# A change to a kernel

A Trainium2 kernel in Tile. Each change is traced through the code before it is run; then its result is given, and at the end why.

## The inputs

From the reference program:

~~~python
D_MODEL = 1024
BATCH = 1
SEQ = 256
DEPTH = 1
N_HEADS = 8
HEAD_DIM = D_MODEL // (2 * N_HEADS)
V_DIM = 2 * HEAD_DIM
ATT_QK_WIDTH = N_HEADS * 2 * HEAD_DIM
ATT_V_WIDTH = N_HEADS * V_DIM
ROPE_DIM = HEAD_DIM // 4
ROPE_THETA = 500000.0
Q_BLOCK = 128
POOL_WINDOWS = (2, 4, 8, 16)
N_POOL_GROUPS = 4
POOL_GROUP_IN = 128
POOL_WIDTH = N_POOL_GROUPS * POOL_GROUP_IN
POOL_GROUP_OUT = D_MODEL // N_POOL_GROUPS
N_BRANCHES = 2
D_FF = 4 * D_MODEL
IN_WIDTH = 2 * ATT_QK_WIDTH + ATT_V_WIDTH + POOL_WIDTH + N_BRANCHES * D_MODEL
RMS_EPS = 1e-6
MEM_LEN = 256
HEAD_DIM_2 = 64
NSA_HEADS = D_MODEL // 128
NSA_KV_HEADS = NSA_HEADS // 4
NSA_GROUP = NSA_HEADS // NSA_KV_HEADS
NSA_WIDTH = NSA_HEADS * HEAD_DIM_2
NSA_KV_WIDTH = NSA_KV_HEADS * HEAD_DIM_2
CMP_BLOCK = 32
CMP_STRIDE = 16
CMP_HIDDEN = 2 * HEAD_DIM_2
SLC_BLOCK = 64
N_SELECT = 8
WINDOW = 256
NSA_QBLOCK = SLC_BLOCK
GLA_HEADS = 4
GLA_DK = 64
GLA_DV = 128
GLA_KEY_WIDTH = GLA_HEADS * GLA_DK
GLA_GATE_RANK = 16
def setup_inputs(seed=0):
    out = dict(first_inputs(seed))
    for name, value in second_inputs(seed + 1).items():
        if name != "x":
            out[name + "_2"] = value
    return out
def setup_inputs(seed=0):
    import zlib
    import numpy as np
    out = dict(_drawn_inputs(seed))
    spreads = {}
    factors = {'lam_k1': 3.466,
     'lam_q2': 3.657,
     'subln_g': 5.096,
     'norm_mlp_g': 2.691,
     'ln_mix_g_2': 3.661,
     'nsa_gate_b_2': 5.892,
     'cmp_pos_k_2': 8.0,
     'gla_b_alpha_2': 3.26,
     'gla_norm_g_2': 8.0,
     'ln_x_g_2': 8.0,
     'ln_mem_g_2': 8.0,
     'ln_ffn_g_2': 13.692,
     'conv_b_2': 18.196,
     'ln_final_g_2': 7.948,
     'cmp_pos_v_2': 3.666}
    for name, (base, spread) in spreads.items():
        noise = np.random.default_rng([zlib.crc32(name.encode()), seed]).standard_normal(out[name].shape)
        drawn = base * np.exp(spread * noise) if base else spread * noise
        out[name] = __import__('jax').numpy.asarray(drawn.astype(out[name].dtype))
    for name, factor in factors.items():
        out[name] = (out[name] * factor).astype(out[name].dtype)
    return out
~~~

## The kernel

This version passes the check below. Parts that the changes do not touch are left out, as marked.

~~~python
import math
from contextlib import ExitStack, contextmanager
import numpy as np
import concourse.bass as bass
import concourse.tile as tile
from concourse import mybir
F32 = mybir.dt.float32
F32R = mybir.dt.float32r
I32 = mybir.dt.int32
AF = mybir.ActivationFunctionType
OP = mybir.AluOpType
AX = mybir.AxisListType
PSUM = bass.MemoryType.PSUM
P = 128
S = 256
D = 1024
NT = 2
EPS = 1e-6
NEG = -1e30
LAM_INIT = 0.8 - 0.6 * math.exp(-0.3 * 0)
CH = 1024
def constants():
# ... lines 23 to 41 left out
    same = (p[:, None] // 64) == (p[None, :] // 64)
# ... lines 43 to 63 left out
CONSTS = constants()
GROUPS = (("invf",), ("band",),
          ("alibi", "slopes", "qtab", "cmpbias0", "cmpbias1", "cmprow", "glatri", "tri16", "rem16", "chunk16", "sel", "blk"), ("causal",))
BLOBS = [np.concatenate([CONSTS[n] for n in g], 1) for g in GROUPS]
def body(tc, I, C, out, dbg=None):
    nc = tc.nc
    V, A, G, PE, SP = nc.vector, nc.scalar, nc.gpsimd, nc.tensor, nc.sync
    es = ExitStack()
    def pool(stack, name, bufs=1, **kw):
        return stack.enter_context(tc.tile_pool(name=name, bufs=bufs, **kw))
    def later(n):
        return tc.high_priority(offset=-n)
    def dump(name, ap):
        if dbg is not None and name in dbg:
            SP.dma_start(dbg[name], ap)
# ... lines 79 to 87 left out
    mmp = pool(es, "mm", 2, space=PSUM)
    tpp = pool(es, "tp", 2, space=PSUM)
    def bcast_dram(src, n, off=0):
        return bass.AP(tensor=src.tensor, offset=src.offset + off, ap=[[0, P], [1, n]])
    cst = {}
    def load_consts(gi, pl, eng):
        names, blob = GROUPS[gi], BLOBS[gi]
        t = pl.tile([P, blob.shape[1]], F32, name=f"cst{gi}")
        eng.dma_start(t, C[gi])
        o = 0
        for n in names:
            w = CONSTS[n].shape[1]
            cst[n] = t[:, o:o + w]
            o += w
    x = xp.tile([P, NT, D], F32, name="x")
    xsrc = I["x"][0].rearrange("(t p) d -> p t d", p=P)
    neghalf = consts.tile([P, 8], F32, name="neghalf")
    V.memset(neghalf, -0.5)
    ones = consts.tile([P, P], F32, name="ones")
    G.memset(ones, 1.0)
    warm = consts.tile([P, 8], F32, name="warm")
    A.activation(warm, neghalf, AF.Sin)
    gnames = ("norm_attn_g", "norm_mlp_g", "final_norm_g", "ln_mix_g_2", "ln_x_g_2", "ln_mem_g_2", "ln_ffn_g_2")
    def load_gain(t, nm, eng=A):
        src = I[nm] if len(I[nm].shape) == 2 else I[nm].rearrange("(o n) -> o n", o=1)
        eng.dma_start(t, src.rearrange("o (k p) -> (o k) p", p=P))
    gin0 = consts.tile([8, P], F32, name="gin0")
# ... lines 115 to 117 left out
    ident = consts.tile([P, P], F32, name="ident")
    G.affine_select(ident, ones, [[1, P]], OP.is_equal, 0.0, base=0, channel_multiplier=-1)
    def gain(src, n=D, eng=G):
        t = gbcp.tile([P, D], F32, name="gain")
        eng.dma_start(t[:, :n], bcast_dram(src, n))
        return t
    def gains_T(gin, n):
        tp = tpp.tile([P, 4, P], F32, name="tp")
        PE.transpose(tp[:, 0, 0:n], gin, ident[0:n, 0:n])
        g = consts.tile([P, n], F32, name=f"gT{n}")
        ins = V.tensor_copy(g, tp[:, 0, 0:n]).ins
        return g, ins
    gate = []
    def split(hi, lo, src, sub=V):
        ia = A.activation(hi, src, AF.Copy)
        iv = sub.tensor_tensor(lo, src, hi.bitcast(F32), op=OP.subtract)
        return ia.ins, iv.ins
    def wchunk_fine(w, nk, n):
        raw = rawp.tile([P, CH], F32, name="raw")
        hi = hip.tile([P, CH], F32R, name="whi")
        lo = lop.tile([P, CH], F32R, name="wlo")
        for k in range(nk):
            SP.dma_start(raw[:, k * n:(k + 1) * n], w[k * P:(k + 1) * P, :])
        def at(k):
            sl = slice(k * n, (k + 1) * n)
            return split(hi[:, sl], lo[:, sl], raw[:, sl], V)
        return (hi.rearrange("p (k n) -> p k n", n=n), lo.rearrange("p (k n) -> p k n", n=n)), at
    def wchunk(srcs, nk, n, made=None):
        raw = rawp.tile([P, CH], F32, name="raw")
# ... lines 147 to 154 left out
        hi = hip.tile([P, CH], F32R, name="whi")
        lo = lop.tile([P, CH], F32R, name="wlo")
        with behind(gate):
            ends = split(hi[:, :nk * n], lo[:, :nk * n], raw[:, :nk * n])
        if made is not None:
            made.append(ends)
        return (hi[:, :nk * n].rearrange("p (k n) -> p k n", n=n),
                lo[:, :nk * n].rearrange("p (k n) -> p k n", n=n))
    def mm3(ps, sh, sl, mh, ml, start, stop):
        PE.matmul(ps, sh, mh, start=start, stop=False)
        PE.matmul(ps, sh, ml, start=False, stop=False)
        PE.matmul(ps, sl, mh, start=False, stop=stop)
    def mm_both(ps, sh, sl, both, start, stop):
        if start:
            PE.matmul(ps, sh, both, start=True, stop=False)
        PE.matmul(ps[:, 1, :], sl, both[:, 0, :], start=False, stop=False)
        if not start:
            PE.matmul(ps, sh, both, start=False, stop=stop)
    def join(dst, ps, scale=None):
        j = junkp.tile([P, S], F32, name="half", bufs=2)
        A.activation(j, ps[:, 1, :], AF.Copy, scale=1.0 if scale is None else scale)
        if scale is None:
            V.tensor_tensor(dst, ps[:, 0, :], j, op=OP.add)
        else:
            V.scalar_tensor_tensor(dst, ps[:, 0, :], scale, j, op0=OP.mult, op1=OP.add)
    def act_pair(slot):
        both = acts.tile([P, 8, 2, S], F32R, name=f"act{slot}")
        return both[:, :, 0, :], both[:, :, 1, :], both
    def rstd_of(ss, n, dim, r=None):
        if r is None:
            r = small.tile([P, 8], F32, name="rstd")
        if dim == 1:
            G.tensor_scalar(r[:, :n], ss[:, :n], EPS, None, op0=OP.add)
        else:
            G.tensor_scalar(r[:, :n], ss[:, :n], 1.0 / dim, EPS, op0=OP.mult, op1=OP.add)
        G.tensor_tensor(r[:, :n], r[:, :n], neghalf[:, :n], op=OP.pow)
        return r
    def mean_sq(src):
        ss = small.tile([P, 8], F32, name="ss")
        j = junkp.tile([P, D], F32, name="junk")
        A.activation(j, src, AF.Square, scale=D ** -0.5, accum_out=ss[:, 0:1])
        return ss
    def keep(nm):
        return consts.tile([P, 1], F32, name=nm)
    def rstd_row(src, nm):
        return rstd_of(mean_sq(src), 1, 1, keep(nm))
    def scaled(r, c, nm):
        o = keep(nm)
        G.tensor_scalar(o, r, c, None, op0=OP.mult)
        return o
    @contextmanager
    def behind(inss):
        with ExitStack() as st:
            for i in inss or ():
                st.enter_context(tc.issue_after(i))
            yield
    def gain_prod(src, g, t, b):
        ps = tpp.tile([P, 4, P], F32, name="tp")
        for j in range(4):
            PE.transpose(ps[:, j, :], src[:, (4 * b + j) * P:(4 * b + j + 1) * P], ident)
        p = junkp.tile([P, 4, P], F32, name="prod", bufs=2)
        i = V.tensor_tensor(p, ps, g[:, 4 * b:4 * b + 4, None].to_broadcast([P, 4, P]), op=OP.mult)
        return p, i.ins
    def gain_split(p, hl, t, k):
        h, l = (a[:, k:k + 2, t * P:(t + 1) * P] for a in hl[:2])
        return split(h, l, p[:, k % 4:k % 4 + 2, :])
    def gain_T(src, g, hl, t, halves=(0, 1)):
        for b in halves:
            p, _ = gain_prod(src, g, t, b)
            for k in (4 * b, 4 * b + 2):
                ends = gain_split(p, hl, t, k)
        return ends
    def rows_bc(pl, rs):
        ps = tpp.tile([P, 4, P], F32, name="tp")
        for t in range(NT):
            dg = junkp.tile([P, P], F32, name="diag", bufs=2)
            V.tensor_scalar(dg, ident, rs[t], None, op0=OP.mult)
            PE.matmul(ps[:, t, :], ones, dg, start=True, stop=True)
        o = pl.tile([P, S], F32, name="rbc")
        A.activation(o, ps[:, 0:2, :].rearrange("p t c -> p (t c)"), AF.Copy)
        return o
    def split_T(src, kts, hi, lo, t, scale=None):
        for b in range(0, kts, 4):
            n = min(4, kts - b)
            ps = tpp.tile([P, 4, P], F32, name="tp")
            for j in range(n):
                PE.transpose(ps[:, j, :], src[:, (b + j) * P:(b + j + 1) * P], ident)
            h = hi[:, b:b + n, t * P:(t + 1) * P]
            l = lo[:, b:b + n, t * P:(t + 1) * P]
            A.activation(h, ps[:, :n, :], AF.Copy, scale=1.0 if scale is None else scale)
            if scale is None:
                V.tensor_tensor(l, ps[:, :n, :], h.bitcast(F32), op=OP.subtract)
            else:
                V.scalar_tensor_tensor(l, ps[:, :n, :], scale, h.bitcast(F32), op0=OP.mult, op1=OP.subtract)
    def linB(hl, kts, srcs, n, evac, by_token=False, pre=(), banks=None, pairs=False):
        h, l = hl[:2]
        per = max(1, CH // n)
        ch = list(pre)
        for k0 in range(len(ch) * per, kts, per):
            nk = min(per, kts - k0)
            rows = (lambda ap: ap[:, :, k0:k0 + nk, :]) if pairs else (lambda ap: ap[k0 * P:(k0 + nk) * P, :])
            ch.append((k0, nk, wchunk([(rows(ap), off) for ap, off in srcs], nk, n)))
        bp, bn = banks or (mmp, "mm")
        ps = [bp.tile([P, 512], F32, name=bn) for _ in range(NT)]
        if by_token:
            order = [(c, t) for t in range(NT) for c in ch]
        else:
            order = [(c, t) for c in ch for t in range(NT)]
        for (k0, nk, (wh, wl)), t in order:
            sl = slice(t * P, (t + 1) * P)
            for j in range(nk):
                k = k0 + j
                mm3(ps[t][:, :n], h[:, k, sl], l[:, k, sl], wh[:, j, :], wl[:, j, :], k == 0, k == kts - 1)
            if k0 + nk == kts:
                evac(t, ps[t])
    def linA(hl, kts, w, ev):
        both = hl[2]
        per = CH // 256
        ch = [wchunk([(w[k0 * P:(k0 + per) * P, :], 0)], per, 256) for k0 in range(0, kts, per)]
        for m in range(2):
            ps = mmp.tile([P, 2, S], F32, name="mm") if m == 0 else tpp.tile([P, 4, P], F32, name="tp").rearrange(
                "p (a b) c -> p a (b c)", a=2)
            for k in range(kts):
                sl = slice(m * P, (m + 1) * P)
                wh, wl = ch[k // per]
                j = k % per
                mm_both(ps, wh[:, j, sl], wl[:, j, sl], both[:, k], k == 0, k == kts - 1)
            ev(ps, m, True)
    def first_pair(hl, ws, evs, ends, rows):
        both = hl[2]
        per = CH // 256
        chs = [[], []]
        for k0 in range(0, 8, per):
            for w, ch in zip(ws, chs):
                if len(chs[0]) + len(chs[1]) == 3:
                    gate[:] = ends
                ch.append(wchunk([(w[k0 * P:(k0 + per) * P, :], 0)], per, 256))
        pss = [[(mmp, php)[i].tile([P, 512], F32, name=("mm", "ph")[i]).rearrange("p (a c) -> p a c", a=2) for _ in range(2)] for i in range(2)]
        for c in range(2):
            if c == 1 and rows is not None:
                rows()
            for ch, ps, ev in zip(chs, pss, evs):
                wh, wl = ch[c]
                for m in range(2):
                    sl = slice(m * P, (m + 1) * P)
                    for j in range(per):
                        k = c * per + j
                        mm_both(ps[m], wh[:, j, sl], wl[:, j, sl], both[:, k], k == 0, k == 7)
                    if c == 1:
                        ev(ps[m], m, False)
    def mm_out(acc, hl_of, wh, wl, j, t, start, stop):
        zh, zl = hl_of
        for n in range(2):
            sl = slice(n * 512, (n + 1) * 512)
            PE.matmul(acc[t, n], zh, wh[:, j, sl], start=start, stop=False)
            PE.matmul(acc[t, n], zh, wl[:, j, sl], start=False, stop=False)
        for n in range(2):
            sl = slice(n * 512, (n + 1) * 512)
            PE.matmul(acc[t, n], zl, wh[:, j, sl], start=False, stop=stop)
    def add_res(acc, t, n, r=None):
        xa = x[:, t, n * 512:(n + 1) * 512]
        if r is None:
            V.tensor_tensor(xa, acc[t, n], xa, op=OP.add)
        else:
            V.scalar_tensor_tensor(xa, acc[t, n], r, xa, op0=OP.mult, op1=OP.add)
    def accs(pl):
        return {(t, n): pl.tile([P, 512], F32, name="ph") for t in range(NT) for n in range(2)}
    def last_rows(acc, parts, t, add, after=None, first=False):
        for n in range(2):
            sl = slice(n * 512, (n + 1) * 512)
            for i, (zh, zl, wh, wl) in enumerate(parts):
                if n == 1 and after is not None and i == len(parts) - 1:
                    after(t, 0)
                mm3(acc[t, n], zh, zl, wh[:, 0, sl], wl[:, 0, sl], first and i == 0, i == len(parts) - 1)
            add(acc, t, n)
        if after is not None:
            return after(t, 1)
    def out_proj(hl, kts, w, accp, after, add=add_res):
        h, l = hl[:2]
        acc = accs(accp)
        ch = [wchunk([(w[k * P:(k + 1) * P, :], 0)], 1, D) for k in range(kts)]
        k0 = kts - 4
        for k in range(k0):
            for t in range(NT):
                sl = slice(t * P, (t + 1) * P)
                mm_out(acc, (h[:, k, sl], l[:, k, sl]), *ch[k], 0, t, k == 0, False)
        held = []
        for n in range(2):
            ns = slice(n * 512, (n + 1) * 512)
            for t in range(NT):
                sl = slice(t * P, (t + 1) * P)
                for k in range(k0, kts):
                    if k == kts - 1 and held:
                        after(*held.pop())
# ... lines 349 to 352 left out
        return after(*held.pop())
    w_in = I["w_in"][0]
    hT = act_pair("a")
    g0T, ins = gains_T(gin0, 8)
    wk0 = w_in[:, D:D + 512]
    pre, pre_split = wchunk_fine(wk0, 2, 512)
    pre = [(0, 2, pre)]
    SP.dma_start(x[:, 1, :], xsrc[:, 1, :])
    def more(k0):
        made = []
        pre.append((k0, 2, wchunk([(wk0[k0 * P:(k0 + 2) * P, :], 0)], 2, 512, made)))
        return made[0]
    last = {}
    def queue(f, *a):
        with behind(last.values()):
            ends = f(*a)
        last.update((i.engine, i) for i in ends)
    prods = {}
    def products(t, b):
        prods[t, b], i = gain_prod(x[:, t, :], g0T, t, b)
        return [i]
    def prod_split(t, k):
        return gain_split(prods[t, k // 4], hT, t, k)
    queue(lambda: [ins])
    queue(products, 0, 0)
    queue(products, 0, 1)
    queue(prod_split, 0, 0)
    queue(pre_split, 0)
    queue(prod_split, 0, 2)
    queue(pre_split, 1)
    queue(prod_split, 0, 4)
    queue(prod_split, 0, 6)
    queue(products, 1, 0)
    queue(products, 1, 1)
    queue(prod_split, 1, 0)
    queue(prod_split, 1, 2)
    queue(more, 2)
    queue(prod_split, 1, 4)
    queue(prod_split, 1, 6)
    queue(more, 4)
    queue(more, 6)
    ends = list(last.values())
    r1 = []
    for t in range(NT):
        with behind(ends):
            r1.append(rstd_row(x[:, t, :], f"r1_{t}"))
    r1h = [scaled(r1[t], 0.5, f"r1h_{t}") for t in range(NT)]
    r1q = [scaled(r1[t], 0.125, f"r1q_{t}") for t in range(NT)]
    with ExitStack() as ph:
        b1 = pool(ph, "b1")
# ... lines 403 to 405 left out
        be = ph.enter_context(ExitStack())
        b1e = pool(be, "b1e")
        pos = b1.tile([P, NT], I32, name="pos")
        G.dma_start(pos, I["positions"].rearrange("o (t p) -> p (o t)", p=P))
        load_consts(0, b1, G)
        with behind(ends):
            posf = b1.tile([P, NT], F32, name="posf")
            V.tensor_copy(posf, pos)
            ang = b1.tile([P, 2, NT, 8], F32, name="ang")
            turn = b1.tile([P, 2, NT, 8], F32, name="turn")
            turni = b1.tile([P, NT, 8], I32, name="turni")
# ... lines 417 to 433 left out
            cs = b1.tile([P, NT, 16], F32, name="cs")
            sn = b1.tile([P, NT, 16], F32, name="sn")
            A.activation(sn[:, :, 8:16], turn[:, 0], AF.Sin)
            sin = A.activation(cs[:, :, 0:8], turn[:, 1], AF.Sin).ins
            V.tensor_scalar(sn[:, :, 0:8], sn[:, :, 8:16], -1.0, None, op0=OP.mult)
            V.tensor_copy(cs[:, :, 8:16], cs[:, :, 0:8])
        qT = b1.tile([P, 8, S], F32, name="qT")
        kT = b1.tile([P, 8, S], F32, name="kT")
        vs = b1.tile([P, NT, D], F32, name="v")
        def rope(t, v):
            g = v.rearrange("p (g d) -> p g d", d=64)
            ta = b1r.tile([P, 8, 16], F32, name="ropea")
            tb = b1r.tile([P, 8, 16], F32, name="ropeb")
            G.tensor_tensor(ta, g[:, :, 0:16], cs[:, t, None, :].to_broadcast([P, 8, 16]), op=OP.mult)
            G.tensor_tensor(tb[:, :, 0:8], g[:, :, 8:16], sn[:, t, None, 0:8].to_broadcast([P, 8, 8]), op=OP.mult)
            G.tensor_tensor(tb[:, :, 8:16], g[:, :, 0:8], sn[:, t, None, 8:16].to_broadcast([P, 8, 8]), op=OP.mult)
            G.tensor_tensor(g[:, :, 0:16], ta, tb, op=OP.add)
        evacs = []
        def qk_half(dst, base, sc, half, pre=(), banks=None):
            def ev(t, ps):
                v = b1r.tile([P, 512], F32, name="qk")
                evacs.append(A.activation(v, ps, AF.Identity, scale=sc[t]).ins)
                rope(t, v)
                with later(60):
                    tp = tpp.tile([P, 4, P], F32, name="tp")
                    for j in range(4):
                        PE.transpose(tp[:, j, :], v[:, j * P:(j + 1) * P], ident)
                V.tensor_copy(dst[:, 4 * half:4 * half + 4, t * P:(t + 1) * P], tp)
            linB(hT, 8, [(w_in[:, base + 512 * half:base + 512 * half + 512], 0)], 512, ev, pre=pre, banks=banks)
        qk_half(kT, D, r1, 0, pre)
        qk_half(qT, 0, r1q, 0, banks=(php, "sc"))
        ups = b1e.tile([P, NT, 512], F32, name="ups")
        def ev(t, ps):
            A.activation(ups[:, t, :], ps, AF.Identity, scale=r1[t])
        linB(hT, 8, [(w_in[:, 3 * D:3 * D + 512], 0)], 512, ev)
        with behind(evacs[1:2]):
            load_consts(1, b1e, A)
            load_consts(3, b1, A)
        gin = b1.tile([48, P], F32, name="gin")
        for i, nm in enumerate(gnames[1:]):
            load_gain(gin[8 * i:8 * i + 8, :], nm, G)
        wpool = rawp.tile([P, CH], F32, name="raw")
# ... lines 476 to 478 left out
        dT = b1e.tile([P, 4, S], F32, name="dT")
        band = cst["band"].rearrange("p (g c) -> p g c", g=4)
        for gp in range(2):
            ps = tpp.tile([P, 4, P], F32, name="tp")
            pv = ps.rearrange("p (a b) c -> p a (b c)", a=2)
            for i in range(2):
                g = 2 * gp + i
                u0, u1 = (ups[:, t, g * P:(g + 1) * P] for t in range(NT))
                PE.matmul(pv[:, i, 0:P], u0, band[:, g, 0:P], start=True, stop=True)
                PE.matmul(pv[:, i, P:S], u1, band[:, g, P + 16:], start=True, stop=False)
                PE.matmul(pv[:, i, P:P + 16], u0, band[:, g, P:P + 16], start=False, stop=True)
            V.tensor_copy(dT[:, 2 * gp:2 * gp + 2, :], pv)
        mrg = b1.tile([P, NT, D], F32, name="mrg")
        for t in range(NT):
            for n in range(2):
                ps = tpp.tile([P, 4, P], F32, name="tp")
                pv = ps.rearrange("p (a b) c -> p a (b c)", a=2)
                for i in range(2):
                    PE.matmul(pv[:, i, :], dT[:, 2 * n + i, t * P:(t + 1) * P], wpv[:, 2 * n + i, :], start=True, stop=True)
                sl = slice(n * 512, (n + 1) * 512)
                V.scalar_tensor_tensor(mrg[:, t, sl], ps.rearrange("p a b -> p (a b)"), 0.5, psbc[:, sl],
                                       op0=OP.mult, op1=OP.mult)
        be.close()
        b1l = pool(ph, "b1l", 2)
        lamv = b1.tile([P, 4, 64], F32, name="lamv")
        for i, nme in enumerate(("lam_q1", "lam_k1", "lam_q2", "lam_k2")):
            G.dma_start(lamv[:, i, :], bcast_dram(I[nme], 64))
        with behind(ends + [sin]):
            lams = b1.tile([P, 4], F32, name="lams")
            lamj = b1.tile([P, 64], F32, name="lamj")
# ... lines 509 to 512 left out
            neglam = b1.tile([P, 1], F32, name="neglam")
            V.scalar_tensor_tensor(neglam, lams[:, 3:4], -LAM_INIT, lams[:, 2:3], op0=OP.add, op1=OP.subtract)
        subg = b1.tile([P, P], F32, name="subg")
        G.dma_start(subg, bcast_dram(I["subln_g"], P))
        V.tensor_scalar(subg, subg, 0.5 * (1.0 - LAM_INIT), None, op0=OP.mult)
        def v_half(half):
            def ev(t, ps):
                A.activation(vs[:, t, half * 512:(half + 1) * 512], ps, AF.Identity, scale=r1[t])
            linB(hT, 8, [(w_in[:, 2 * D + 512 * half:2 * D + 512 * half + 512], 0)], 512, ev)
        def gates(g, use):
            def ev(t, ps):
                th = b1l.tile([P, 512], F32, name="th", bufs=4)
                A.activation(th, ps, AF.Tanh, scale=r1h[t])
                use(t, th)
            c0 = 3 * D + 512 + 512 * g
            linB(hT, 8, [(w_in[:, c0:c0 + 512], 0)], 512, ev)
        def attn_unit(t, h0, nh, obank):
            W = (t + 1) * P
            bank = [php.tile([P, 512], F32, name="sc") for _ in range(2)]
            mask = cst["causal"][:, S - W:S]
            sp = b1l.tile([P, 2, nh, W], F32, name="sp")
            st = small.tile([P, 2, 8], F32, name="nmax")
            sm = small.tile([P, 2, 8], F32, name="psum")
            bvs = [b[:, :nh * W].rearrange("p (h w) -> p h w", w=W) for b in bank]
            for i in range(nh):
                for c in range(2):
                    PE.matmul(bvs[c][:, i, :], qT[c * 64:(c + 1) * 64, h0 + i, t * P:(t + 1) * P],
                              kT[c * 64:(c + 1) * 64, h0 + i, 0:W], start=True, stop=True)
            for c in range(2):
                bv = bvs[c]
# ... lines 543 to 547 left out
            rs = small.tile([P, 2, 8], F32, name="rsum")
            V.reciprocal(rs[:, :, :nh], sm[:, :, :nh])
            cf = small.tile([P, 8], F32, name="coef")
# ... lines 551 to 554 left out
            tp = tpp.tile([P, 4, P], F32, name="tp")
            for i in range(nh):
                for kt in range(t + 1):
                    PE.transpose(tp[:, i * (t + 1) + kt, :], sp[:, 0, i, kt * P:(kt + 1) * P], ident)
            wT = b1l.tile([P, 4, P], F32, name="wT")
            V.tensor_copy(wT, tp)
# ... lines 561 to 567 left out
        def attn_quad(t, q):
            ob = opp.tile([P, 4, P], F32, name="o")
# ... lines 570 to 573 left out
            ss = small.tile([P, 8], F32, name="ss")
            junk = b1l.tile([P, P], F32, name="junk")
# ... lines 576 to 580 left out
            a = b1l.tile([P, 4, P], F32, name="a", bufs=4)
# ... lines 582 to 601 left out
        gT, _ = gains_T(gin, 48)
# ... lines 603 to 607 left out
            def pooled(t, th):
                V.scalar_tensor_tensor(mrg[:, t, sl], th, 1.0, mrg[:, t, sl], op0=OP.add, op1=OP.mult)
            def attended(t, th):
                av = aq[t, q].rearrange("p h d -> p (h d)")
                V.scalar_tensor_tensor(av, th, 1.0, av, op0=OP.add, op1=OP.mult)
                V.tensor_add(mrg[:, t, sl], mrg[:, t, sl], av)
                split_T(mrg[:, t, sl], 4, mT[0][:, 4 * q:4 * q + 4], mT[1][:, 4 * q:4 * q + 4], t)
# ... lines 615 to 618 left out
    with ExitStack() as ph:
# ... lines 620 to 624 left out
        def after(t, b):
            ends = gain_T(x[:, t, :], gcol["norm_mlp_g"], h2, t, (b,))
            if b:
                with behind(ends):
                    r = rstd_row(x[:, t, :], f"r2_{t}")
                    sq = keep(f"r2sq_{t}")
                    G.tensor_tensor(sq, r, r, op=OP.mult)
                    r2.append(sq)
            return ends
        ends = out_proj(mT, 8, I["w_out"][0], php, after)
        dump("x1", x)
        w_up, w_down = I["w_up"][0], I["w_down"][0]
        NB = 16
        zs = {}
        def relu2(b):
            z = {}
            def ev(ps, m, whole):
                if not z:
                    z["r"] = zp.tile([P, 2, S], F32, name="relu")
                    zs[b] = [zp.tile([P, 2, S], F32R, name=nm) for nm in ("zh", "zl")]
                join(z["r"][:, m, :], ps)
                if whole and m == 0:
                    return
                ms = slice(0 if whole else m, m + 1)
                r = z["r"][:, ms]
                zh, zl = (a[:, ms] for a in zs[b])
                V.scalar_tensor_tensor(r, r, 0.0, r, op0=OP.max, op1=OP.mult)
                A.activation(zh, r, AF.Copy)
                V.tensor_tensor(zl, r, zh.bitcast(F32), op=OP.subtract)
            return ev
        def up_w(b):
            return w_up[:, b * 256:(b + 1) * 256]
        def down_w(b):
            return [wchunk([(w_down[b * 256 + j * P:b * 256 + (j + 1) * P, :], 0)], 1, D) for j in range(2)]
        def rows(b, ws, t):
            return [(zs[b][0][:, j, t * P:(t + 1) * P], zs[b][1][:, j, t * P:(t + 1) * P], *ws[j]) for j in range(2)]
        hT = act_pair("b")
        rr, rx = [], []
        def after(t, b):
# ... lines 664 to 670 left out
            sq = small.tile([P, 1], F32, name="rsq")
# ... lines 672 to 695 left out
    with ExitStack() as ph:
# ... lines 697 to 700 left out
        w1b = acts.tile([P, 2, 16, P], F32, name="acta")
# ... lines 702 to 705 left out
        kv1 = b2.tile([P, NT, 512], F32, name="kv1")
        def ev(t, ps):
            A.activation(kv1[:, t, :], ps, AF.Identity, scale=rr[t])
        linB(hT, 8, [(w2[:, 512:1024], 0)], 512, ev, by_token=True)
        qT = b2.tile([P, 4, S], F32, name="qT2")
        def ev(t, ps):
            qs = junkp.tile([P, 4, 2, 64], F32, name="prod", bufs=2)
            A.activation(qs.rearrange("p g k d -> p k g d"),
                         ps.rearrange("p (k g d) -> p k g d", k=2, g=4), AF.Identity, scale=rrq[t])
            tp = tpp.tile([P, 4, P], F32, name="tp")
            for g in range(4):
                PE.transpose(tp[:, g, :], qs[:, g].rearrange("p k d -> p (k d)"), ident)
            V.tensor_tensor(qT[:, :, t * P:(t + 1) * P], tp, cst["qtab"][:, :, None].to_broadcast([P, 4, P]), op=OP.mult)
        linB(hT, 8, [(w2[:, 0:512], 0)], 512, ev, banks=(php, "ph"))
        kv2 = b2.tile([P, NT, 296], F32, name="kv2")
        def ev(t, ps):
            A.activation(kv2[:, t, :], ps[:, :296], AF.Identity, scale=rr[t])
        linB(hT, 8, [(w2[:, 1024:1304], 0), (w2[:, 2840:2856], 280)], 296, ev)
        ksT = b2.tile([P, S], F32, name="ksT")
        kwT = b2.tile([P, S], F32, name="kwT")
        tp = tpp.tile([P, 4, P], F32, name="tp")
# ... lines 727 to 731 left out
        gb = b2.tile([P, 24], F32, name="gb")
        G.dma_start(gb, bcast_dram(I["nsa_gate_b_2"], 24))
        gt = b2.tile([P, NT, 24], F32, name="gt")
# ... lines 735 to 740 left out
        sps = php.tile([P, 2, 2, P], F32, name="ph")
# ... lines 742 to 748 left out
        posin = b2.tile([32, P], F32, name="posin")
        for a, nm in enumerate(("cmp_pos_k_2", "cmp_pos_v_2")):
            G.dma_start(posin[16 * a:16 * a + 16, :], I[nm][0].rearrange("(m r) d -> m (r d)", r=2))
        tp = tpp.tile([P, 4, P], F32, name="tp")
        PE.transpose(tp[:, 0, 0:32], posin, ident[0:32, 0:32])
        posT = b2.tile([P, 32], F32, name="posT")
        V.tensor_copy(posT, tp[:, 0, 0:32])
        hps = php.tile([P, P], F32, name="ph")
        cm = []
        for a in range(2):
            ab = []
            for half in range(2):
                c = b2r.tile([P, 8, 2, 16], F32, name=f"cmp{a}{half}", bufs=1)
# ... lines 762 to 777 left out
        hsb = b2.tile([P, P], F32, name="hsb")
        A.activation(hsb, hps, AF.Copy)
        tp = tpp.tile([P, 4, P], F32, name="tp")
        PE.transpose(tp[:, 0, :], hsb, ident)
        hz, hx, hy = (b2.tile([P, 64], F32, name=nm) for nm in ("hz", "hx", "hy"))
# ... lines 783 to 789 left out
        hd = b2.tile([P, 2, 2, 16], F32, name="hid")
# ... lines 791 to 794 left out
        w2c = b2.tile([P, 2, 64], F32, name="w2c")
        for a, nm in enumerate(("cmp_w2_k_2", "cmp_w2_v_2")):
            G.dma_start(w2c[:, a, :], I[nm][0])
        tp = tpp.tile([P, 4, P], F32, name="tp")
        for kvh in range(2):
            PE.matmul(tp[kvh * 64:(kvh + 1) * 64, 0, 0:16], w2c[:, 0, :], hid[0][:, kvh, :], start=True, stop=True)
        kcT = b2.tile([P, 2, 16], F32, name="kcT")
# ... lines 802 to 805 left out
        hrep = b2.tile([P, 2, 4, 16], F32, name="hrep")
        V.tensor_copy(hrep, hid[1][:, :, None, :].to_broadcast([P, 2, 4, 16]))
        tp = tpp.tile([P, 4, P], F32, name="tp")
        PE.matmul(tp[:, 0, 0:64], hrep.rearrange("p k g n -> p (k g n)"), w2c[:, 1, :], start=True, stop=True)
        vbd = b2.tile([P, 8, 64], F32, name="vbd")
        V.tensor_tensor(vbd, tp[:, 0, None, 0:64].to_broadcast([P, 8, 64]),
                        cst["blk"][:, :, None].to_broadcast([P, 8, 64]), op=OP.mult)
        pTs = b2.tile([P, 2, NT, 2, 4, P], F32, name="thm")
        def cmp_probs(t):
            s = b2r.tile([P, 8, 16], F32, name="cs_")
            bank = php.tile([P, 4, 2, 16], F32, name="ph")
# ... lines 817 to 821 left out
            mx = small.tile([P, 8], F32, name="cmx")
# ... lines 823 to 827 left out
            cf = small.tile([P, 8], F32, name="ccf")
# ... lines 829 to 831 left out
            tp = tpp.tile([P, 4, P], F32, name="tp")
            PE.transpose(tp[:, 0, :], s.rearrange("p h n -> p (h n)"), ident)
            pT = b2r.tile([P, P], F32, name="pcT")
            V.tensor_copy(pT, tp[:, 0, :])
            return pT
        def nsa_probs(t, br):
            W = (t + 1) * P
# ... lines 839 to 841 left out
            for g0 in range(0, 4, ng):
                banks = [php.tile([P, 512], F32, name="ph")[:, :ng * W].rearrange("p (h w) -> p h w", w=W)
# ... lines 844 to 849 left out
                sp = b2r.tile([P, 2, ng, W], F32, name="nsp")
                st = small.tile([P, 2, 4], F32, name="nmax2")
                sm = small.tile([P, 2, 4], F32, name="nsum")
# ... lines 853 to 864 left out
                cf = small.tile([P, 2, 4], F32, name="ncf")
# ... lines 866 to 872 left out
                for n, (kt, vg) in enumerate(groups):
                    tp = tpp.tile([P, 4, P], F32, name="tp")
# ... lines 875 to 885 left out
        brn = [b2.tile([P, 4, S], F32R, name=f"brn{p}") for p in "hl"]
        def nsa(t):
            ob = php.tile([P, 4, P], F32, name="ph")
# ... lines 889 to 902 left out
        pab = acts.tile([P, 2, 2, NT, 512], F32, name="acta")
        pa, pb = pab[:, 0], pab[:, 1]
        qkb, vb, rg = pa[:, 0], pa[:, 1], pb[:, 0]
        gng = b2.tile([P, P], F32, name="gng")
        G.dma_start(gng, bcast_dram(I["gla_norm_g_2"], P))
        V.tensor_scalar(gng, gng, 0.5, None, op0=OP.mult)
        def gla_proj():
            def ev(t, ps):
                A.activation(qkb[:, t, :], ps, AF.Identity, scale=rr[t])
            linB(hT, 8, [(w2[:, 1304:1816], 0)], 512, ev)
            def ev(t, ps):
                A.activation(vb[:, t, :], ps, AF.Identity, scale=rr[t])
            linB(hT, 8, [(w2[:, 1816:2328], 0)], 512, ev)
            def ev(t, ps):
                th = junkp.tile([P, 512], F32, name="prod", bufs=2)
                A.activation(th, ps, AF.Tanh, scale=rrh[t])
                V.scalar_tensor_tensor(rg[:, t, :], th, 1.0, ps, op0=OP.add, op1=OP.mult)
                rv = rg[:, t, :].rearrange("p (h e) -> p h e", h=4)
                V.scalar_tensor_tensor(rv, rv, rr[t], gng[:, None, :].to_broadcast([P, 4, P]), op0=OP.mult, op1=OP.mult)
            linB(hT, 8, [(w2[:, 2328:2840], 0)], 512, ev)
        og = pb[:, 1].rearrange("p t (h e) -> p t h e", h=4)
        def gla(bg):
            g1 = ExitStack()
            be = pool(g1, "bge")
            wa2 = be.tile([17, 256], F32, name="wa2")
            G.dma_start(wa2[0:16, :], I["gla_w_alpha2_2"][0])
            G.dma_start(wa2[16:17, :], I["gla_b_alpha_2"])
            alT = be.tile([17, NT, P], F32, name="alT")
            V.memset(alT, 1.0)
            tp = tpp.tile([P, 4, P], F32, name="tp")
# ... lines 933 to 935 left out
            ps = php.tile([P, NT, 256], F32, name="ph")
            for t in range(NT):
                PE.matmul(ps[:, t, :], alT[:, t, :], wa2, start=True, stop=True)
            la = be.tile([P, NT, 256], F32, name="la")
            lb = be.tile([P, NT, 256], F32, name="lb")
# ... lines 941 to 946 left out
            ks = bg.tile([P, NT, 256], F32, name="ks")
            dps = php.tile([P, 2, 4], F32, name="ph")
            dec = bg.tile([P, 2, 4], F32, name="dec")
            qdT = bg.tile([P, 2, S], F32, name="qdT")
            kdT = bg.tile([P, 2, S], F32, name="kdT")
            for t in range(NT):
                bp = php.tile([P, 2, 256], F32, name="ph")
                PE.matmul(bp[:, 0, :], cst["tri16"], la[:, t, :], start=True, stop=True)
                PE.matmul(bp[:, 1, :], cst["rem16"], la[:, t, :], start=True, stop=True)
                eb = be.tile([P, 2, 256], F32, name="eb")
                en = be.tile([P, 256], F32, name="en")
# ... lines 958 to 965 left out
                tp = tpp.tile([P, 4, P], F32, name="tp")
# ... lines 967 to 974 left out
            att = bl.tile([P, 2, 2, NT, P], F32, name="att")
            abanks = [php.tile([P, 2, NT, P], F32, name="ph") for _ in range(2)]
# ... lines 977 to 985 left out
            st = bl.tile([P, 3, 2, P], F32, name="st")
            for n in range(3):
                t, c = divmod(n, 2)
                rows = slice(c * 64, (c + 1) * 64)
                bank = php.tile([P, 2, P], F32, name="ph")
# ... lines 991 to 1001 left out
            banks = [[php.tile([P, 2, P], F32, name="ph") for _ in range(2)] for _ in range(NT)]
# ... lines 1003 to 1019 left out
            for t in range(NT):
                ss = small.tile([P, 8], F32, name="ss")
                for e in range(2):
                    junk = junkp.tile([P, P], F32, name="diag", bufs=2)
# ... lines 1024 to 1029 left out
        thm = b2.tile([P, NT, 2 * D], F32, name="thm")
        def merges(n):
            def ev(t, ps):
                A.activation(thm[:, t, n * 512:(n + 1) * 512], ps, AF.Tanh, scale=rrh[t])
            linB(hT, 8, [(w2[:, 2856 + 512 * n:2856 + 512 * n + 512], 0)], 512, ev)
# ... lines 1035 to 1044 left out
            def ev(t, ps):
                V.scalar_tensor_tensor(mix[:, t, sl], thm[:, t, sl], 1.0, ps, op0=OP.add, op1=OP.mult)
# ... lines 1047 to 1053 left out
        for n in range(2):
            sl = slice(n * 512, (n + 1) * 512)
            def ev(t, ps):
                tmp = junkp.tile([P, 512], F32, name="prod", bufs=2)
                V.scalar_tensor_tensor(tmp, thm[:, t, D + n * 512:D + (n + 1) * 512], 1.0, ps, op0=OP.add, op1=OP.mult)
                V.tensor_tensor(tmp, mix[:, t, sl], tmp, op=OP.add)
                split_T(tmp, 4, mixT[0][:, 4 * n:4 * n + 4], mixT[1][:, 4 * n:4 * n + 4], t, scale=0.5)
            linB(brg, 4, [(I["w_branch_gla_2"][0][:, sl], 0)], 512, ev, banks=((mmp, "mm"), (php, "ph"))[n])
    hx = act_pair("b")
    with ExitStack() as ph:
        b3 = pool(ph, "b3")
        b3r = pool(ph, "b3r", 4)
        mem = b3.tile([P, NT, D], F32, name="mem")
        SP.dma_start(mem, I["mem_2"][0].rearrange("(t p) d -> p t d", p=P))
        memb = b3.tile([P, 8, 2, S], F32R, name="memT")
# ... lines 1069 to 1073 left out
        def add_first(acc, t, n):
            xa = x[:, t, n * 512:(n + 1) * 512]
            V.scalar_tensor_tensor(xa, xa, rx[t], acc[t, n], op0=OP.mult, op1=OP.add)
        r3 = []
        def after(t, b):
            ends = gain_T(x[:, t, :], gcol["ln_x_g_2"], hx, t, (b,))
            if b:
                with behind(ends):
                    r3.append(rstd_row(x[:, t, :], f"r5_{t}"))
            return ends
        ends = out_proj(mixT, 8, I["w_out_2"][0], php, after, add_first)
        dump("x3", x)
        wkv = I["w_xkv_2"][0]
        kx = b3.tile([P, 4, S], F32, name="kx")
        vx = b3.tile([P, NT, 512], F32, name="vx")
        qx = b3.tile([P, 4, S], F32, name="qx")
        def k_part(i):
            def ev(ps, m, whole):
                join(kx[:, 2 * i + m, :], ps)
            linA(memT, 8, wkv[:, i * 256:(i + 1) * 256], ev)
        def q_part(i):
            def ev(ps, m, whole):
                join(qx[:, 2 * i + m, :], ps, 128 ** -0.5)
            linA(hx, 8, I["w_xq_2"][0][:, i * 256:(i + 1) * 256], ev)
        def v_part():
            def ev(t, ps):
                A.activation(vx[:, t, :], ps, AF.Copy)
            linB(memT, 8, [(wkv[:, 512:1024], 0)], 512, ev)
        def probs(t, hp):
            tk = slice(t * P, (t + 1) * P)
            bank = php.tile([P, 2, S], F32, name="ph")
            for i in range(2):
                PE.matmul(bank[:, i, :], qx[:, 2 * hp + i, tk], kx[:, 2 * hp + i, :], start=True, stop=True)
            st = small.tile([P, 8], F32, name="xmax")
            V.tensor_reduce(st[:, 0:2], bank, axis=AX.X, op=OP.max, negate=True)
            V.tensor_scalar(st[:, 0:2], st[:, 0:2], r3[t], None, op0=OP.mult)
            sp = b3r.tile([P, 2, S], F32, name="xsp")
            sm = small.tile([P, 8], F32, name="xsum")
# ... lines 1112 to 1116 left out
            with later(60):
                tp = tpp.tile([P, 4, P], F32, name="tp")
# ... lines 1119 to 1121 left out
            pT = b3r.tile([P, 4, P], F32, name="xpT")
# ... lines 1123 to 1125 left out
        def weighted(t, hp, pT):
            tk = slice(t * P, (t + 1) * P)
            ob = php.tile([P, 2, P], F32, name="ph")
            for i in range(2):
                h = 2 * hp + i
                for mt in range(2):
                    PE.matmul(ob[:, i, :], vx[:, mt, h * P:(h + 1) * P], pT[:, 2 * i + mt, :],
                              start=mt == 0, stop=mt == 1)
            hh = oxT[0][:, 2 * hp:2 * hp + 2, tk]
            A.activation(hh, ob, AF.Copy)
            V.tensor_tensor(oxT[1][:, 2 * hp:2 * hp + 2, tk], ob, hh.bitcast(F32), op=OP.subtract)
# ... lines 1137 to 1146 left out
    with ExitStack() as ph:
# ... lines 1148 to 1150 left out
        FF = 2816
        NM = FF // P
        NB = NM // 2
        cin = fp.tile([96, P], F32, name="cin")
# ... lines 1155 to 1159 left out
        def after(t, b):
            ends = gain_T(x[:, t, :], gcol["ln_ffn_g_2"], hf, t, (b,))
            if b:
                with behind(ends):
                    r6.append(rstd_row(x[:, t, :], f"r6_{t}"))
            return ends
        ends = out_proj(oxT, 4, I["w_xo_2"][0], php, after)
        dump("x4", x)
        tp = tpp.tile([P, 4, P], F32, name="tp")
        PE.transpose(tp[:, 0, 0:4 * NM], cin[0:4 * NM, :], ident[0:4 * NM, 0:4 * NM])
        cw = fp.tile([P, 4, NM], F32, name="cw")
        V.tensor_copy(cw, tp[:, 0, 0:4 * NM].rearrange("p (a m) -> p a m", m=NM))
        zs, bc = {}, []
        def gated(b):
            st = {}
            def ev_u(ps, m, whole):
                if "u" not in st:
                    st["u"] = zp.tile([P, 2, S], F32, name="u", bufs=2)
                    st["y"] = zp.tile([P, 2, S], F32, name="y")
# ... lines 1179 to 1196 left out
            def ev_g(ps, m, whole):
                if "g" not in st:
                    st["g"] = zp.tile([P, 2, S], F32, name="g", bufs=2)
                join(st["g"][:, m, :], ps)
                if b and m == 1:
                    product(st["g"], slice(0, 2))
            def product(g, ms):
                if b not in zs:
                    zs[b] = [zp.tile([P, 2, S], F32R, name=nm) for nm in ("zh2", "zl2")]
                y = st["y"][:, ms]
                zh, zl = (a[:, ms] for a in zs[b])
                V.tensor_tensor(y, y, g, op=OP.mult)
                A.activation(zh, y, AF.Copy)
                V.tensor_tensor(zl, y, zh.bitcast(F32), op=OP.subtract)
            return ev_u, ev_g
        def up_ws(b):
            return w_up[:, b * 256:(b + 1) * 256], w_up[:, FF + b * 256:FF + (b + 1) * 256]
        def rows(b, ws, t):
            return [(zs[b][0][:, j, t * P:(t + 1) * P], zs[b][1][:, j, t * P:(t + 1) * P], *ws[j]) for j in range(2)]
        osrc = out[0].rearrange("(t p) d -> p t d", p=P)
        def final_rows(b, w):
            sss = [small.tile([P, 8], F32, name="ss") for _ in range(NT)]
            xos = [zp.tile([P, D], F32, name="xo", bufs=2) for _ in range(NT)]
            tails = [mmp.tile([P, 512], F32, name="mm")[:, 0:256] for _ in range(2)]
            def piece(t, c0, c1, ps, parts, first):
                sl = slice(c0, c1)
                for i, (zh, zl, wh, wl) in enumerate(parts):
                    mm3(ps, zh, zl, wh[:, 0, sl], wl[:, 0, sl], first and i == 0, i == len(parts) - 1)
                return V.scalar_tensor_tensor(x[:, t, sl], ps, r6[t], x[:, t, sl], op0=OP.mult, op1=OP.add).ins
            def square(t, sl, n, eng):
                xa = x[:, t, sl]
                if eng is A:
                    jk = junkp.tile([P, D], F32, name="junk")
                    A.activation(jk[:, sl], xa, AF.Square, scale=D ** -0.5, accum_out=sss[t][:, n:n + 1])
                else:
                    V.scalar_tensor_tensor(xos[t][:, sl], xa, 1.0 / D, xa, op0=OP.mult, op1=OP.mult,
                                           accum_out=sss[t][:, n:n + 1])
            def gained(t, sl):
                V.tensor_tensor(xos[t][:, sl], x[:, t, sl], gfin[:, sl], op=OP.mult)
            def scale(t, n):
                s0 = sss[t][:, 0:1]
                i = V.scalar_tensor_tensor(s0, s0, EPS, sss[t][:, n:n + 1], op0=OP.add, op1=OP.add).ins
                G.tensor_tensor(s0, s0, neghalf[:, 0:1], op=OP.pow)
                return s0, i
# ... lines 1241 to 1286 left out
_INS = ["x", "positions", "norm_attn_g", "w_in", "lam_q1", "lam_k1", "lam_q2", "lam_k2", "subln_g", "w_pool",
# ... lines 1288 to 1292 left out
def kernel(**inputs):
# ... lines 1294 to 1297 left out
    for name in _INS:
        a = np.ascontiguousarray(inputs[name])
        arrays[f"in_{name}"] = a
        aps[name] = nc.dram_tensor(f"in_{name}", a.shape, mybir.dt.from_np(a.dtype), kind="ExternalInput").ap()
    cs = []
    for i, b in enumerate(BLOBS):
        arrays[f"const_{i}"] = b
        cs.append(nc.dram_tensor(f"const_{i}", b.shape, F32, kind="ExternalInput").ap())
    out = nc.dram_tensor("out", (1, S, D), F32, kind="ExternalOutput").ap()
# ... lines 1307 to 1311 left out
~~~

## The check

Each version is built for the chip and then run in the instruction-level simulator with its race detector on. The run must end, and the outputs must be finite and agree with the reference within bounds. A version can fail by a data race, a semaphore race, a deadlock, NaN or inf, wrong values, a read of memory that it has not written, or a refusal by the build. The simulator fills memory that was never written with NaN and refuses most reads of bytes that still belong to an earlier tile. Tile gives a tile its slot at its first write; tiles of one tag take their slots in the order in which the code first writes them, while other ready work may be reordered; a deadlock over slots is found when the kernel is built.

## Change 1, to the kernel above

~~~diff
--- before.py
+++ after.py
@@ -208,13 +208,13 @@
             for i in inss or ():
                 st.enter_context(tc.issue_after(i))
             yield
-    def gain_prod(src, g, t, b):
+    def gain_prod(src, g, t, b, pe=False):
         ps = tpp.tile([P, 4, P], F32, name="tp")
         for j in range(4):
-            PE.transpose(ps[:, j, :], src[:, (4 * b + j) * P:(4 * b + j + 1) * P], ident)
+            ip = PE.transpose(ps[:, j, :], src[:, (4 * b + j) * P:(4 * b + j + 1) * P], ident)
         p = junkp.tile([P, 4, P], F32, name="prod", bufs=2)
         i = V.tensor_tensor(p, ps, g[:, 4 * b:4 * b + 4, None].to_broadcast([P, 4, P]), op=OP.mult)
-        return p, i.ins
+        return (p, i.ins, ip.ins) if pe else (p, i.ins)
     def gain_split(p, hl, t, k):
         h, l = (a[:, k:k + 2, t * P:(t + 1) * P] for a in hl[:2])
         return split(h, l, p[:, k % 4:k % 4 + 2, :])
@@ -369,28 +369,52 @@
         last.update((i.engine, i) for i in ends)
     prods = {}
     def products(t, b):
-        prods[t, b], i = gain_prod(x[:, t, :], g0T, t, b)
-        return [i]
+        prods[t, b], *ends = gain_prod(x[:, t, :], g0T, t, b, True)
+        return ends
     def prod_split(t, k):
         return gain_split(prods[t, k // 4], hT, t, k)
+    first_ps = [mmp.tile([P, 512], F32, name="mm") for _ in range(NT)]
+    def warm_up(n):
+        for _ in range(n):
+            i = PE.matmul(first_ps[1][:, 0:P], ones, ones, start=True, stop=True)
+        return [i.ins]
+    def first_rows(t, k0, k1):
+        sl = slice(t * P, (t + 1) * P)
+        for k in range(k0, k1):
+            wh, wl = pre[k // 2][2]
+            j = k % 2
+            PE.matmul(first_ps[t], hT[0][:, k, sl], wh[:, j, :], start=k == 0, stop=False)
+            PE.matmul(first_ps[t], hT[0][:, k, sl], wl[:, j, :], start=False, stop=False)
+            i = PE.matmul(first_ps[t], hT[1][:, k, sl], wh[:, j, :], start=False, stop=k == 7)
+        return [i.ins]
     queue(lambda: [ins])
     queue(products, 0, 0)
     queue(products, 0, 1)
+    queue(warm_up, 9)
     queue(prod_split, 0, 0)
     queue(pre_split, 0)
+    queue(first_rows, 0, 0, 1)
     queue(prod_split, 0, 2)
     queue(pre_split, 1)
+    queue(products, 1, 0)
+    queue(first_rows, 0, 1, 2)
+    queue(prod_split, 1, 0)
+    queue(more, 2)
+    queue(products, 1, 1)
+    queue(first_rows, 1, 0, 2)
+    queue(prod_split, 1, 2)
+    queue(first_rows, 0, 2, 4)
     queue(prod_split, 0, 4)
+    queue(first_rows, 1, 2, 4)
+    queue(prod_split, 1, 4)
+    queue(more, 4)
+    queue(first_rows, 0, 4, 6)
+    queue(first_rows, 1, 4, 6)
     queue(prod_split, 0, 6)
-    queue(products, 1, 0)
-    queue(products, 1, 1)
-    queue(prod_split, 1, 0)
-    queue(prod_split, 1, 2)
-    queue(more, 2)
-    queue(prod_split, 1, 4)
     queue(prod_split, 1, 6)
-    queue(more, 4)
     queue(more, 6)
+    queue(first_rows, 0, 6, 8)
+    queue(first_rows, 1, 6, 8)
     ends = list(last.values())
     r1 = []
     for t in range(NT):
@@ -449,7 +473,7 @@
             G.tensor_tensor(tb[:, :, 8:16], g[:, :, 0:8], sn[:, t, None, 8:16].to_broadcast([P, 8, 8]), op=OP.mult)
             G.tensor_tensor(g[:, :, 0:16], ta, tb, op=OP.add)
         evacs = []
-        def qk_half(dst, base, sc, half, pre=(), banks=None):
+        def qk_half(dst, base, sc, half, done=None, banks=None):
             def ev(t, ps):
                 v = b1r.tile([P, 512], F32, name="qk")
                 evacs.append(A.activation(v, ps, AF.Identity, scale=sc[t]).ins)
@@ -459,8 +483,12 @@
                     for j in range(4):
                         PE.transpose(tp[:, j, :], v[:, j * P:(j + 1) * P], ident)
                 V.tensor_copy(dst[:, 4 * half:4 * half + 4, t * P:(t + 1) * P], tp)
-            linB(hT, 8, [(w_in[:, base + 512 * half:base + 512 * half + 512], 0)], 512, ev, pre=pre, banks=banks)
-        qk_half(kT, D, r1, 0, pre)
+            if done:
+                for t in range(NT):
+                    ev(t, done[t])
+                return
+            linB(hT, 8, [(w_in[:, base + 512 * half:base + 512 * half + 512], 0)], 512, ev, banks=banks)
+        qk_half(kT, D, r1, 0, first_ps)
         qk_half(qT, 0, r1q, 0, banks=(php, "sc"))
         ups = b1e.tile([P, NT, 512], F32, name="ups")
         def ev(t, ps):
~~~

### Trace

1. The diff, hunk by hunk.
- `gain_prod` gains `pe=False` and can also return the last PE transpose. It touches a "tp" PSUM tile and a "prod" tile (`junkp`, `bufs=2`).
- `products` unpacks three values and returns the V and the PE instruction, so `last` gains a PE entry.
- `first_ps` is two `[P, 512]` F32 tiles of tag "mm". `warm_up` and `first_rows` write them on PE.
- The queue order changes. `products(1, 0)` and `products(1, 1)` move ahead of several splits, and PE steps are interleaved.
- `qk_half` takes `done` instead of `pre`, and its first call evacuates `first_ps` directly.

2. Return values. `prods[t, b], *ends = gain_prod(..., True)` unpacks `(p, i.ins, ip.ins)`, so `prods` holds the tile and `ends` holds `[V mult, PE transpose]`. The other caller, `gain_T`, uses `p, _ = gain_prod(src, g, t, b)` with `pe` False and gets two values. Both unpackings fit.

3. `warm_up(9)`. Each matmul has stationary `ones` and moving `ones`, `[128, 128]` F32 in SBUF, written by `G.memset(ones, 1.0)`. The output is `first_ps[1][:, 0:P]`, 512 bytes in one bank, with start and stop set. Does this leave 9·128 in the K sums? `first_rows(1, 0, 2)` opens at k = 0 with `start=k == 0`, over all 512 columns. The Trainium skill's PSUM page says such a matmul clears the written bits of the bank and overwrites. Matmuls complete in program order. The residue is gone, and this suspicion closes there.

4. Accumulation in `first_ps`. For t = 0 the ranges are 0-1, 1-2, 2-4, 4-6, 6-8. For t = 1 they are 0-2, 2-4, 4-6, 6-8. Each k from 0 to 7 appears once. Start falls only on the first matmul of k = 0, stop on the last of k = 7. The tiles are separate 2 KiB banks, so one start does not clear the other's bits. The three products per k are those of `mm3`. The operands are F32R halves, as before.

5. Operand producers, by queue position.
- `first_rows(0, 0, 1)`: hT k = 0 from `prod_split(0, 0)`, weight rows from `pre_split(0)`. Both come earlier.
- `first_rows(0, 1, 2)`: hT k = 1 from `prod_split(0, 0)`, weights from `pre_split(1)`. Earlier.
- `first_rows(1, 0, 2)`: `prod_split(1, 0)`. Earlier.
- `first_rows(0, 2, 4)`: `prod_split(0, 2)` and `more(2)`, which makes `pre[1]`. Earlier.
- `first_rows(1, 2, 4)`: `prod_split(1, 2)`. Earlier.
- The 4-6 pair: `prod_split(0, 4)`, `prod_split(1, 4)`, `more(4)`. Earlier.
- The last pair: `prod_split(0, 6)`, `prod_split(1, 6)`, `more(6)`. Earlier.
No read precedes its writer, and `pre[k // 2]` always exists. `wchunk` is partly left out, but its printed end returns the `(hi, lo)` pair that is indexed.

6. Slots of "mm". `mmp` has 2 slots. `first_ps[1]` is written first by `warm_up`, then `first_ps[0]` by `first_rows(0, 0, 1)`. Both slots are free. The next "mm" users come in the linB for `ups`, since the Q projection takes `banks=(php, "sc")`. Both `first_ps` tiles are read by `A.activation(v, ps, AF.Identity, scale=sc[t])` in the first `qk_half` call, before that. No knot forms here.

7. Slots of "prod". The line is `p = junkp.tile([P, 4, P], F32, name="prod", bufs=2)`, and four tiles are made in this stretch: (0,0), (0,1), (1,0), (1,1). The readers of (t,b) are `prod_split(t, 4b)` and `prod_split(t, 4b+2)`, through `prods[t, k // 4]`. Walking the new order:
- `products(0, 0)`: slot 0. Readers: `prod_split(0, 0)`, `prod_split(0, 2)`.
- `products(0, 1)`: slot 1. Readers: `prod_split(0, 4)`, `prod_split(0, 6)`.
- `prod_split(0, 0)`, then `prod_split(0, 2)`: tile (0,0) has had its last reader.
- `products(1, 0)`: takes slot 0. Readers: `prod_split(1, 0)`, `prod_split(1, 2)`.
- `prod_split(1, 0)`: one of the two readers of (1,0) is past.
- `more(2)`, then `products(1, 1)`: a third live tile is asked for. Slot 1 still holds (0,1), with neither reader queued yet. Slot 0 still holds (1,0), with `prod_split(1, 2)` outstanding.

8. Can the outstanding readers run ahead of the V mult of `products(1, 1)`, as reordered ready work? `queue` runs each call under `behind(last.values())`, and `behind` enters `tc.issue_after(i)` for each entry. That adds an edge to `i` from every traced instruction on i's engine. After `products(1, 1)`, `last.update((i.engine, i) for i in ends)` makes the V entry that mult. The next queued call with V work is `prod_split(1, 2)`. Its subtract, `sub.tensor_tensor(lo, src, hi.bitcast(F32), op=OP.subtract)` with `sub=V`, reads tile (1,0) and must issue after the mult. `prod_split(0, 4)` and `prod_split(0, 6)` follow in the same V chain. So reordering cannot free a slot.

9. The cycle is closed. The V mult of `products(1, 1)` needs a "prod" slot. Slot 0 frees only after the subtract of `prod_split(1, 2)`. Slot 1 frees only after the subtracts of `prod_split(0, 4)` and `prod_split(0, 6)`. Each of these is ordered behind that mult on V. The ScalarE halves of `prod_split(1, 2)` and `prod_split(0, 4)` may go ahead, but they do not end the V reads.

10. Cross-check against the order before the change. All four splits of t = 0 preceded `products(1, 0)` and `products(1, 1)`, so (0,0) and (0,1) had both been fully read and at most two "prod" tiles were live. The count of two agreed with that order and disagrees with the new one, where three must be live.

11. "tp" tiles. `gains_T` is followed by the ps of each `gain_prod`. Each ps is released by its own V mult, and two slots suffice up to (1,0). The ps of (1,1) is written by its transposes, but the blocked mult never reads it. No separate fault arises here.

12. Later code. `done[t]` is a list element of shape `[P, 512]`, and `ev` reads it whole. `if done:` tests a list of two and is true. No value or legality fault is seen.

13. Weighing. Values, PSUM flags, "mm" slots and operand order all close. What remains is the "prod" tag: three live tiles over two slots, with the V edges placing every releasing read behind the write that wants the slot. It holds on every schedule, because the edges are explicit. The forecast is a slot deadlock, found when the kernel is built, at the mult of `products(1, 1)`.

Verdict before the run: it deadlocks (chance of passing: 3 in 100).

### Result

The version deadlocked.

~~~text
DeadlockException: Deadlock detected!
Tile prod_171 (needed by I-172, InstTensorTensor from kernel.py::216) is waiting for a slot of tag 'prod' (without tag= or offset=, a tile's tag is its name) of pool 'junk' (bufs=2); all of that tag's slots are held by prod_126, prod_153.
Tile raw_343 (needed by I-344, InstDMACopy from kernel.py::154) is waiting for a slot of tag 'raw' (without tag= or offset=, a tile's tag is its name) of pool 'raw' (bufs=4); all of that tag's slots are held by raw_197, raw_219, raw_331, raw_337.
If the tiles on a line above must be live at the same time, raise bufs= for their tag or give some of them another tag.
[cut]
~~~

## Trying a fix

Steps 7 to 9 found this: I-172 at line 216 is the mult of `products(1, 1)`, and `prod_126`, `prod_153` are tiles (0,1), (1,0). The `raw_343` line likely follows from stalled V splits. Queuing `products(1, 1)` after `prod_split(1, 2)` frees (1,0) first.

~~~diff
--- before.py
+++ after.py
@@ -401,7 +401,7 @@
     queue(prod_split, 1, 0)
     queue(more, 2)
-    queue(products, 1, 1)
     queue(first_rows, 1, 0, 2)
     queue(prod_split, 1, 2)
+    queue(products, 1, 1)
     queue(first_rows, 0, 2, 4)
     queue(prod_split, 0, 4)
~~~

At the moved mult only (0,1) is live, so (1,1) makes two tiles for two slots. Its readers `prod_split(1, 4)` and `prod_split(1, 6)` still follow it. Each `first_rows` still follows its producers, and no space is added. The remaining risk is a second slot wait in "whi", "wlo" or "raw", whose pools are partly left out; in queue order each weight chunk is consumed before the next but one is made. Chance of passing: 90 in 100.

The patched version passed the check.

The run confirms that the moved line ends the deadlock with nothing behind it; the patched version was not run on a chip. The patch cures the fault. It gives up queuing the transposes of `products(1, 1)` ahead of `first_rows(1, 0, 2)`; the rest of the change stays. By the count of live tiles, a third slot for "prod" would let the change keep its own order, if the space allows; that was not run. That the `raw_343` wait followed from the stalled splits agrees with the pass.

## Why change 1 failed

A new tile needs one slot that is unused or whose holder's last use can run before the tile's first write. Here that order is set by the code: `queue` runs each call under `behind(last.values())`, so a split queued after a product has its V subtract issued after that product's multiply. Before the change, all four splits of t = 0 stood ahead of both products of t = 1, which kept the live tiles at two.

On a chip. The build stops while the instructions are being ordered, so no program exists and nothing reaches a chip.

The trace in hindsight. The forecast was right. Step 7 decided it by counting three live "prod" tiles over two slots, and steps 8 and 9 closed the cycle through the V edges. The figure in step 3 is wrong. It asks about "9·128", but every `warm_up` matmul has `start=True`, so each overwrites and the residue is 128. Its conclusion that k = 0 replaces it stands. The trace did not foresee the "raw" line. The pass of the patched version supports steps 4 to 6 on values and "mm" slots, since those lines are kept there. Step 5 used the printed end of the partly left-out `wchunk`, and no order it relied on was contradicted.

To carry over. When calls in an explicitly chained queue are reordered, count the live tiles of each tag at every new tile. Check that for at least one slot no use of the tile that holds it is ordered, directly or through other waits, behind the new tile's first write.
